# Gated delta-net preparation: key and query squares split wholly on the Vector engine, decay operands built earlier in the phase, and an explicit wait before the value transposes

A Trainium2 kernel in raw Bass, reviewed for correctness before it was run.

## The reference

~~~python
import jax, jax.numpy as jnp
from jax import lax
import numpy as np
D_MODEL = 2048
BATCH = 1
SEQ = 256
DEPTH = 1
CHUNK = 64
EPS = 1e-6
GLA_HEADS = 4
GLA_DK = 128
GLA_DV = 256
GLA_GATE_RANK = 16
GLA_GATE_TAU = 16.0
GDN_HEADS = 8
GDN_DK = 128
GDN_DV = 128
GDN_CONV = 4
MIX_WIDTH = GLA_HEADS * GLA_DV + GDN_HEADS * GDN_DV
GLA_QK = GLA_HEADS * GLA_DK
GLA_V = GLA_HEADS * GLA_DV
GDN_QK = GDN_HEADS * GDN_DK
GDN_V = GDN_HEADS * GDN_DV
SPLIT_SIZES = (GLA_QK, GLA_QK, GLA_V, GLA_GATE_RANK, GLA_V,
               GDN_QK, GDN_QK, GDN_V, GDN_HEADS, GDN_HEADS, GDN_V)
IN_COLS = sum(SPLIT_SIZES)
D_FF = ((8 * D_MODEL // 3 + 255) // 256) * 256
kernel_name = "hybrid_gla_gated_deltanet_block"
def rms_norm(x, w):
    xf = x.astype(jnp.float32)
    y = xf * lax.rsqrt(jnp.mean(xf * xf, axis=-1, keepdims=True) + EPS)
    return y * w.astype(jnp.float32)
def l2_norm(x):
    return x * lax.rsqrt(jnp.sum(x * x, axis=-1, keepdims=True) + EPS)
def to_chunks(t, n_heads):
    b, l, f = t.shape
    d = f // n_heads
    n = l // CHUNK
    return t.reshape(b, n, CHUNK, n_heads, d).transpose(1, 0, 3, 2, 4)
def from_chunks(t):
    n, b, h, c, d = t.shape
    return t.transpose(1, 0, 3, 2, 4).reshape(b, n * c, h, d)
def gla_chunked(q, k, v, log_a):
    _, b, h, c, dk = q.shape
    dv = v.shape[-1]
    causal = jnp.tril(jnp.ones((c, c), bool))
    def step(state, inp):
        qc, kc, vc, gc = inp
        cum = jnp.cumsum(gc, axis=-2)
        diff = cum[..., :, None, :] - cum[..., None, :, :]
        decay = jnp.exp(jnp.where(causal[:, :, None], diff, -jnp.inf))
        scores = jnp.einsum('bhtd,bhsd,bhtsd->bhts', qc, kc, decay)
        o = (jnp.einsum('bhts,bhsv->bhtv', scores, vc)
             + jnp.einsum('bhtd,bhdv->bhtv', qc * jnp.exp(cum), state))
        last = cum[..., -1:, :]
        state = (jnp.exp(last)[..., 0, :, None] * state
                 + jnp.einsum('bhsd,bhsv->bhdv', kc * jnp.exp(last - cum), vc))
        return state, o
    s0 = jnp.zeros((b, h, dk, dv), jnp.float32)
    _, o = lax.scan(step, s0, (q, k, v, log_a))
    return o
def gated_delta_chunked(q, k, v, g, beta):
    _, b, h, c, dk = q.shape
    dv = v.shape[-1]
    cum = jnp.cumsum(g, axis=-1)
    diff = cum[..., :, None] - cum[..., None, :]
    incl = jnp.tril(jnp.ones((c, c), bool))
    strict = jnp.tril(jnp.ones((c, c), bool), -1)
    gamma = jnp.exp(jnp.where(incl, diff, -jnp.inf))
    kb = k * beta[..., None]
    a_low = jnp.where(strict, jnp.einsum('nbhtd,nbhsd->nbhts', kb, k) * gamma, 0.0)
    eye = jnp.eye(c, dtype=a_low.dtype)
    rhs = jnp.concatenate([v * beta[..., None], kb * jnp.exp(cum)[..., None]], axis=-1)
    sol = lax.linalg.triangular_solve(eye + a_low, rhs, left_side=True, lower=True)
    u, w = sol[..., :dv], sol[..., dv:]
    attn = jnp.einsum('nbhtd,nbhsd->nbhts', q, k) * gamma
    qd = q * jnp.exp(cum)[..., None]
    kd = k * jnp.exp(cum[..., -1:] - cum)[..., None]
    g_last = jnp.exp(cum[..., -1])
    def step(state, inp):
        u_c, w_c, attn_c, qd_c, kd_c, gl = inp
        v_new = u_c - jnp.einsum('bhtk,bhkv->bhtv', w_c, state)
        o = (jnp.einsum('bhtk,bhkv->bhtv', qd_c, state)
             + jnp.einsum('bhts,bhsv->bhtv', attn_c, v_new))
        state = gl[..., None, None] * state + jnp.einsum('bhsk,bhsv->bhkv', kd_c, v_new)
        return state, o
    s0 = jnp.zeros((b, h, dk, dv), jnp.float32)
    _, o = lax.scan(step, s0, (u, w, attn, qd, kd, g_last))
    return o
def causal_depthwise_conv(x, w):
    ch = x.shape[-1]
    return lax.conv_general_dilated(
        x, w[:, None, :], window_strides=(1,), padding=[(GDN_CONV - 1, 0)],
        dimension_numbers=('NWC', 'WIO', 'NWC'), feature_group_count=ch)
def setup_inputs(seed: int = 0) -> dict:
    key = jax.random.key(seed)
    ks = jax.random.split(key, 20)
    f32 = jnp.float32
    def nrm(k, shape, scale):
        return jax.random.normal(k, shape, f32) * scale
    def gain(k, n):
        return 1.0 + 0.02 * jax.random.normal(k, (n,), f32)
    dt = jnp.exp(jax.random.uniform(ks[9], (GDN_HEADS,), f32, np.log(1e-3), np.log(1e-1)))
    dt_bias = dt + jnp.log(-jnp.expm1(-dt))
    return {
        "x": jax.random.normal(ks[0], (BATCH, SEQ, D_MODEL), f32),
        "attn_norm_w": gain(ks[1], D_MODEL),
        "w_in": nrm(ks[2], (D_MODEL, IN_COLS), D_MODEL ** -0.5),
        "gla_gate_w2": nrm(ks[3], (GLA_GATE_RANK, GLA_QK), GLA_GATE_RANK ** -0.5),
        "gla_gate_b": nrm(ks[4], (GLA_QK,), 0.01),
        "gla_norm_w": gain(ks[5], GLA_DV),
        "gdn_conv_w": nrm(ks[6], (GDN_CONV, 2 * GDN_QK + GDN_V), GDN_CONV ** -0.5),
        "gdn_a_log": jnp.log(jax.random.uniform(ks[7], (GDN_HEADS,), f32, 1.0, 16.0)),
        "gdn_dt_bias": dt_bias,
        "gdn_norm_w": gain(ks[8], GDN_DV),
        "w_out": nrm(ks[10], (MIX_WIDTH, D_MODEL), MIX_WIDTH ** -0.5),
        "ffn_norm_w": gain(ks[11], D_MODEL),
        "w_gate": nrm(ks[12], (D_MODEL, D_FF), D_MODEL ** -0.5),
        "w_up": nrm(ks[13], (D_MODEL, D_FF), D_MODEL ** -0.5),
        "w_down": nrm(ks[14], (D_FF, D_MODEL), D_FF ** -0.5),
        "final_norm_w": gain(ks[15], D_MODEL),
    }
def reference(x, attn_norm_w, w_in, gla_gate_w2, gla_gate_b, gla_norm_w, gdn_conv_w,
              gdn_a_log, gdn_dt_bias, gdn_norm_w, w_out, ffn_norm_w, w_gate, w_up,
              w_down, final_norm_w):
    f32 = jnp.float32
    bsz, seq, _ = x.shape
    h_res = x.astype(f32)
    for _layer in range(DEPTH):
        h = rms_norm(h_res, attn_norm_w)
        p = h @ w_in.astype(f32)
        idx = np.cumsum(SPLIT_SIZES)[:-1].tolist()
        (a_q, a_k, a_v, a_lr, a_gate,
         b_q, b_k, b_v, b_a, b_b, b_z) = jnp.split(p, idx, axis=-1)
        log_a = jax.nn.log_sigmoid(a_lr @ gla_gate_w2.astype(f32) + gla_gate_b.astype(f32)) / GLA_GATE_TAU
        o_a = gla_chunked(to_chunks(a_q * GLA_DK ** -0.5, GLA_HEADS), to_chunks(a_k, GLA_HEADS),
                          to_chunks(a_v, GLA_HEADS), to_chunks(log_a, GLA_HEADS))
        o_a = rms_norm(from_chunks(o_a), gla_norm_w)
        o_a = o_a.reshape(bsz, seq, GLA_V) * jax.nn.silu(a_gate)
        qkv = jax.nn.silu(causal_depthwise_conv(jnp.concatenate([b_q, b_k, b_v], -1),
                                                gdn_conv_w.astype(f32)))
        cq, ck, cv = jnp.split(qkv, [GDN_QK, 2 * GDN_QK], axis=-1)
        cq = l2_norm(cq.reshape(bsz, seq, GDN_HEADS, GDN_DK)) * GDN_DK ** -0.5
        ck = l2_norm(ck.reshape(bsz, seq, GDN_HEADS, GDN_DK))
        g = -jnp.exp(gdn_a_log.astype(f32)) * jax.nn.softplus(b_a + gdn_dt_bias.astype(f32))
        beta = jax.nn.sigmoid(b_b)
        n_ch = seq // CHUNK
        gc = g.reshape(bsz, n_ch, CHUNK, GDN_HEADS).transpose(1, 0, 3, 2)
        bc = beta.reshape(bsz, n_ch, CHUNK, GDN_HEADS).transpose(1, 0, 3, 2)
        o_b = gated_delta_chunked(to_chunks(cq.reshape(bsz, seq, GDN_QK), GDN_HEADS),
                                  to_chunks(ck.reshape(bsz, seq, GDN_QK), GDN_HEADS),
                                  to_chunks(cv, GDN_HEADS), gc, bc)
        o_b = rms_norm(from_chunks(o_b), gdn_norm_w)
        o_b = o_b.reshape(bsz, seq, GDN_V) * jax.nn.silu(b_z)
        mixed = jnp.concatenate([o_a, o_b], axis=-1)
        h_res = h_res + mixed @ w_out.astype(f32)
        hf = rms_norm(h_res, ffn_norm_w)
        ff = jax.nn.silu(hf @ w_gate.astype(f32)) * (hf @ w_up.astype(f32))
        h_res = h_res + ff @ w_down.astype(f32)
    y = rms_norm(h_res, final_norm_w)
    return y.astype(x.dtype)
_drawn_inputs = setup_inputs
def setup_inputs(seed=0):
    import zlib
    import numpy as np
    out = dict(_drawn_inputs(seed))
    spreads = {}
    factors = {'gla_gate_b': 8.0,
     'gla_norm_w': 6.693,
     'gdn_norm_w': 7.032,
     'ffn_norm_w': 4.437,
     'final_norm_w': 2.746}
    for name, (base, spread) in spreads.items():
        noise = np.random.default_rng([zlib.crc32(name.encode()), seed]).standard_normal(out[name].shape)
        drawn = base * np.exp(spread * noise) if base else spread * noise
        out[name] = __import__('jax').numpy.asarray(drawn.astype(out[name].dtype))
    for name, factor in factors.items():
        out[name] = (out[name] * factor).astype(out[name].dtype)
    return out
~~~

## The kernel before

This version passed the check below.

Parts that the change does not touch are left out, as marked.

~~~python
from contextlib import ExitStack
import concourse.bass as bass
from concourse import mybir
F32 = mybir.dt.float32
F32R = mybir.dt.float32r
ALU = mybir.AluOpType
ACT = mybir.ActivationFunctionType
AX_X = mybir.AxisListType.X
P = 128
T = 256
NB = T // P
D = 2048
KT = D // P
DFF = 5632
FT = DFF // P
EPS = 1e-6
DK = 128
GLA_HEADS, GDN_HEADS, RANK = 4, 8, 16
TAU = 16.0
TAPS = 4
BASE = 16
LOG_BASE = 4
LEVELS = 7 - LOG_BASE
BLOCKS = P // BASE
LOWER = BASE // 2
A_Q, A_K, A_V, A_LR, A_GATE = 0, 512, 1024, 2048, 2064
B_Q, B_K, B_V, B_A, B_Z = 3088, 4112, 5136, 6160, 6176
COLS = 256
UNIT = 1024
RING = 4
AHEAD = 2
PHASE_STEPS = 32
CONV_STEPS = (12, 16, 24)
POOL_STEPS = (4, 6, 8, 10)
IN_BLOCKS = [c for p in range(4) for c in (B_K + COLS * p, B_Q + COLS * p, B_V + COLS * p, B_Z + COLS * p)]
IN_BLOCKS += [c for g in range(2) for c in (A_Q + COLS * g, A_K + COLS * g, A_V + 512 * g, A_V + 512 * g + COLS)]
IN_BLOCKS += [A_GATE + COLS * h for h in range(GLA_HEADS)]
NBLK = len(IN_BLOCKS)
BLK_UNITS = KT * COLS // UNIT
NARROW = BLK_UNITS
U_OUT = 1 + NBLK * BLK_UNITS
OUT_UNITS = KT * 512 // UNIT
U_GU = U_OUT + 4 * OUT_UNITS
PAIRS = DFF // COLS
GU_UNITS = 2 * BLK_UNITS
U_DOWN = U_GU + PAIRS * GU_UNITS
DOWN_UNITS = FT * 512 // UNIT
U_END = U_DOWN + 4 * DOWN_UNITS
LAST = RING
ACT_COLS = 768
# ... lines 51 to 56 left out
def pairs_of(i):
    b = BASE << i
    return [(slice(e, e + b), slice(e + b, e + 2 * b)) for e in range(0, P, 2 * b)]
OUT_ORDER = list(range(8, KT)) + list(range(8))
def hybrid_block(nc, x, attn_norm_w, w_in, gla_gate_w2, gla_gate_b, gla_norm_w, gdn_conv_w, gdn_a_log,
# ... lines 62 to 64 left out
    with ExitStack() as ctx:
        def sb(name, words, dt=F32, stack=ctx):
            return stack.enter_context(nc.sbuf_tensor(name, [P, words], dt))
        def sem(name):
            return ctx.enter_context(nc.semaphore(name))
# ... lines 70 to 105 left out
        after, upto = msum[:, 0, :].bitcast(F32), msum[:, 8, :].bitcast(F32)
        kqv = cut(big, 0, 6, T)
        convd = cut(big, 6 * T, 6, T)
        sumsq = cut(big, 12 * T, 4, T)
        sq_hi, sq_lo = cut(mhi_t, 0, 4, T), cut(mlo_t, 0, 4, T)
        g_up_hi, g_up_lo = cut(mhi_t, 4 * T, 4, P), cut(mlo_t, 4 * T, 4, P)
        gkd = big[:, 0:2048].rearrange("p (b l t) -> p b l t", b=2, l=8)
# ... lines 113 to 167 left out
        psd = [ctx.enter_context(nc.psum_tensor(f"psd{i}", [P, 512], F32)) for i in range(2)]
        psm = [ctx.enter_context(nc.psum_tensor(f"psm{i}", [P, 512], F32)) for i in range(6)]
# ... lines 170 to 186 left out
        ones_done = sem("ones_done")
        conv_step, silu_done, sq_done = sem("conv_step"), sem("silu_done"), sem("sq_done")
        sq_hi_done, sq_lo_done, sq_added = sem("sq_hi_done"), sem("sq_lo_done"), sem("sq_added")
        nsum_ps, ln_done, rn_done, kq_normed = sem("nsum_ps"), sem("ln_done"), sem("rn_done"), sem("kq_normed")
        gu_done, decay_ps, cumb_ps, gam_done, ecum_done = (sem("gu_done"), sem("decay_ps"), sem("cumb_ps"),
                                                           sem("gam_done"), sem("ecum_done"))
        bgam_done, vT_ps, kT_ps, kk_ps, qk_ps = sem("bgam_done"), sem("vT_ps"), sem("kT_ps"), sem("kk_ps"), sem("qk_ps")
        vtok_done, ktok_done, nmat_done, attn_done, qdec_done = (sem("vtok_done"), sem("ktok_done"), sem("nmat_done"),
                                                                 sem("attn_done"), sem("qdec_done"))
# ... lines 196 to 220 left out
        def _(sp):
# ... lines 222 to 227 left out
            for b in range(NB):
                for h in range(2):
                    at = slice(h * D // 2, (h + 1) * D // 2)
                    sp.dma_start(resid[:, b, at], x_tok[:, b, at]).then_inc(x_in[2 * b + h], 16)
                if b == 0:
# ... lines 233 to 274 left out
        def _(pool):
# ... lines 276 to 323 left out
            def split_lo(u):
                pool.wait_ge(hi_done, u + 1)
                pool.wait_ge(lo_done, u)
                at = slice(slot(u) * UNIT, (slot(u) + 1) * UNIT)
                nc.gpsimd.tensor_tensor(wlo[:, at], raw[:, at], whi[:, at].bitcast(F32), ALU.subtract).then_inc(lo_done, 1)
            for p in range(4):
                for s in POOL_STEPS:
# ... lines 331 to 339 left out
        def _(act):
# ... lines 341 to 360 left out
            def rms_x(b):
                act.wait_ge(x_in[2 * b], 16)
                nc.scalar.activation(gv_t[:, 0:D // 2], resid[:, b, 0:D // 2], ACT.Square,
                                     accum_out=stat[:, 2 * b:2 * b + 1]).then_inc(ms_act, 1)
                act.wait_ge(ms_total, b + 1)
# ... lines 366 to 406 left out
                        copy(gq[:, g], two, scale=DK ** -0.5).then_inc(evicted, 1)
                    elif j == 1:
                        copy(gk[:, g], two).then_inc(evicted, 1)
                    else:
                        copy(gv[:, 2 * g + j - 2], two).then_inc(evicted, 1)
                else:
                    act.wait_ge(omix_done, 4 + b - 24)
                    nc.scalar.activation(gz, two, ACT.Silu).then_inc(evicted, 1)
                    lnexp_tables()
            def setup(s):
                if s == 11:
                    lnexp_tables()
                    act.wait_ge(tiny_in, 32)
                    nc.scalar.activation(expa, alog_b, ACT.Exp).then_inc(act_tiny, 1)
                    act.wait_ge(ab_done, 2)
                    nc.scalar.activation(tmp_a, ab[:, :, 0:8], ACT.Abs).then_inc(act_tiny, 1)
                    act.wait_ge(act_tiny, 2)
                    nc.scalar.activation(tmp_a, tmp_a, ACT.Exp, scale=-1.0).then_inc(act_tiny, 1)
                    nc.scalar.activation(tmp_b, ab[:, :, 8:16], ACT.Exp, scale=-1.0).then_inc(act_tiny, 1)
                    act.wait_ge(act_tiny, 4)
                    nc.scalar.activation(tmp_a, tmp_a, ACT.Ln, bias=ones[:, 0:1]).then_inc(act_tiny, 1)
                if s in (12, 13):
                    b = s - 12
                    act.wait_ge(logit_ps, b + 1)
                    if b:
                        act.wait_ge(loga_done, b)
                    nc.scalar.activation(gates, psm[1 + b][:, :], ACT.Abs).then_inc(lnexp, 1)
                    act.wait_ge(lnexp, 3 * b + 1)
                    nc.scalar.activation(gates2, gates, ACT.Exp, scale=-1.0).then_inc(lnexp, 1)
                    act.wait_ge(lnexp, 3 * b + 2)
                    nc.scalar.activation(gates, gates2, ACT.Ln, bias=ones[:, 0:1]).then_inc(lnexp, 1)
                if s == 16:
                    act.wait_ge(cum_ps, 1)
                    nc.scalar.activation(tiny[:, 64:96], psm[3][:, 0:32], ACT.Exp).then_inc(cum_exp, 1)
            def silu(p, s):
                j = s - 26
                act.wait_ge(conv_step, 24 * p + 8 * (j + 1))
                if p:
                    act.wait_ge(ks_ps, p)
                nc.scalar.activation(kqv[:, 2 * j:2 * j + 2, :], convd[:, 2 * j:2 * j + 2, :], ACT.Silu).then_inc(silu_done, 1)
                if j < 2:
                    act.wait_ge(silu_done, 3 * p + j + 1)
                    nc.scalar.activation(sq_hi[:, 2 * j:2 * j + 2, :], kqv[:, 2 * j:2 * j + 2, :], ACT.Square).then_inc(sq_hi_done, 1)
            def out_norm(n, ps, sum_ps, width, dv, s, s0, s1):
                if s == s0:
                    act.wait_ge(o_ps, n + 1)
                    if n:
                        act.wait_ge(on_done, n)
                    nc.scalar.activation(orms, ps, ACT.Square).then_inc(osq_done, 1)
                if s == s1:
                    act.wait_ge(osum_ps, n + 1)
                    o = orms.rearrange("p a t -> p (a t)")[:, 0:width]
                    rsqrt(o, sum_ps, o, 1.0 / dv, eps_c, oln_done, n + 1, orms_done)
            def gdn(p, s):
                n = p + 1
                if s == 1:
                    lnexp_tables()
                    act.wait_ge(nsum_ps, 2 * p + 1)
                    rsqrt(sumsq[:, 0:2], psm[0][:, :].rearrange("p (h t) -> p h t", h=2), sumsq[:, 0:2], 1.0, eps_c,
                          ln_done, 2 * p + 1, rn_done)
                    act.wait_ge(nsum_ps, 2 * p + 2)
                    rsqrt(sumsq[:, 2:4], psm[1][:, :].rearrange("p (h t) -> p h t", h=2), sumsq[:, 2:4], float(DK),
                          dk_eps_c, ln_done, 2 * p + 2, rn_done)
                if s == 2:
                    act.wait_ge(decay_ps, n)
                    act.wait_ge(cumb_ps, n)
                    nc.scalar.activation(gam, psm[4][:, :].rearrange("p (j t) -> p j t", j=4), ACT.Exp).then_inc(gam_done, 1)
                    nc.scalar.activation(ecum, psm[5][:, 0:T].rearrange("p (h t) -> p h t", h=2), ACT.Exp).then_inc(ecum_done, 1)
                if s == 3:
                    act.wait_ge(vT_ps, n)
                    copy(vtok, psm[2][:, :].rearrange("p (j t) -> p j t", j=4)).then_inc(vtok_done, 1)
                    act.wait_ge(kT_ps, n)
                    copy(ktok, psm[3][:, :].rearrange("p (j t) -> p j t", j=4)).then_inc(ktok_done, 1)
                if s == 13:
                    act.wait_ge(wT_ps, n)
                    copy(ylow, psm[2][:, :].rearrange("p (j t) -> p j t", j=4)).then_inc(y_done, 1)
                if 14 <= s < 20 and s % 2 == 0:
                    i = (s - 14) // 2
                    act.wait_ge(t1_ps, LEVELS * p + i + 1)
                    ps = psm[3][:, :].rearrange("p (j t) -> p j t", j=4)
                    if i == 0:
                        copy(t1, ps).then_inc(t1_done, 1)
                    else:
# ... lines 490 to 550 left out
            def chunk_tail(c):
                for b in range(NB):
                    act.wait_ge(res_add, 2 * c + b + 1)
                    if 2 * c + b:
                        act.wait_ge(ssq_done, 2 * c + b)
                    nc.scalar.activation(gz.rearrange("p a t -> p (a t)"), resid[:, b, 512 * c:512 * (c + 1)], ACT.Square,
                                         accum_out=stat[:, 8 + 4 * b + c:9 + 4 * b + c]).then_inc(ssq_done, 1)
            for c in range(4):
# ... lines 559 to 596 left out
            def down_square(c, b):
                act.wait_ge(res_add, 8 + 2 * c + b + 1)
                act.wait_ge(ssq_done, 8 + 2 * c + b)
                nc.scalar.activation(fgate, resid[:, b, 512 * c:512 * (c + 1)], ACT.Square,
                                     accum_out=stat[:, 8 + 4 * b + c:9 + 4 * b + c]).then_inc(ssq_done, 1)
            for c in range(4):
# ... lines 603 to 621 left out
        def _(dve):
            def split_lo(u, n=None):
                n = u if n is None else n
                dve.wait_ge(hi_done, n + 1)
                at = slice(slot(u) * UNIT, (slot(u) + 1) * UNIT)
                nc.vector.tensor_tensor(wlo[:, at], raw[:, at], whi[:, at].bitcast(F32), ALU.subtract).then_inc(lo_done, 1)
            def rms_x(b):
                dve.wait_ge(x_in[2 * b + 1], 16)
# ... lines 630 to 639 left out
            def split_hT(n):
                b, g = n % 2, n % 8 // 2
                k, at = slice(4 * g, 4 * g + 4), slice(b * P, (b + 1) * P)
                s = stage[:, n % 2, :].rearrange("p (k t) -> p k t", k=4)
                dve.wait_ge(hT_staged, 4 * n + 4)
                nc.vector.tensor_copy(hhi[:, k, at], s).then_inc(hT_hi, 1)
                dve.wait_ge(hT_hi, n + 1)
                nc.vector.tensor_tensor(hlo[:, k, at], s, hhi[:, k, at].bitcast(F32), ALU.subtract).then_inc(hT_lo, 1)
            rms_x(0)
            rms_x(1)
# ... lines 650 to 653 left out
            def setup(s):
# ... lines 655 to 663 left out
                if s in (12, 13):
                    b = s - 12
                    dve.wait_ge(lnexp, 3 * b + 3)
                    nc.vector.scalar_tensor_tensor(out=loga[:, b, :], in0=psm[1 + b][:, :], scalar=0.0, in1=gates,
                                                   op0=ALU.min, op1=ALU.subtract).then_inc(loga_done, 1)
                if s == 12:
                    dve.wait_ge(act_tiny, 5)
# ... lines 671 to 682 left out
                if s == 15:
                    dve.wait_ge(gdec_step, 5)
                    nc.vector.tensor_copy(g_hi.bitcast(F32R), gdec).then_inc(gdec_step, 1)
                    dve.wait_ge(gdec_step, 6)
                    nc.vector.tensor_tensor(g_lo.bitcast(F32R), gdec, g_hi, ALU.subtract).then_inc(gdec_step, 1)
                if s == 16:
                    dve.wait_ge(loga_done, 2)
                    nc.vector.tensor_copy(loga_hi, loga).then_inc(loga_split, 1)
                    dve.wait_ge(loga_split, 1)
                    nc.vector.tensor_tensor(loga_lo, loga, loga_hi.bitcast(F32), ALU.subtract).then_inc(loga_split, 1)
                if s == 17:
                    dve.wait_ge(cum_exp, 1)
                    dve.wait_ge(gdec_step, 5)
                    nc.vector.tensor_tensor(bsuf, beta, esuf, ALU.mult).then_inc(tiny_done, 1)
                    nc.vector.tensor_scalar(necol, ecol, -1.0, None, ALU.mult).then_inc(tiny_done, 1)
                if s == 24:
                    dve.wait_ge(mask_ready, 1)
                    nc.vector.tensor_tensor(t1[:, 0, :], ident[:, :], block_neg, ALU.mult).then_inc(eye_step, 1)
                    dve.wait_ge(eye_step, 1)
                    nc.vector.tensor_reduce(eye_neg, t1[:, 0, :].rearrange("p (n c) -> p c n", n=BLOCKS), AX_X, ALU.add)\
                        .then_inc(eye_step, 1)
            def conv(p, j):
                dve.wait_ge(evicted, evicted_after(4 * p + j))
                if p == 0 and j == 0:
                    dve.wait_ge(pad_ready, 1)
                    dve.wait_ge(vec_done, 2)
                if p:
                    dve.wait_ge(silu_done, 3 * (p - 1) + j + 1)
                tile0 = {0: 8, 1: 0, 2: 16}[j] + 2 * p
                for tap in range(TAPS):
                    for h in range(2):
                        c = 24 * tap + tile0 + h
                        src = convin[:, 2 * j + h, tap:tap + T]
                        dst = convd[:, 2 * j + h, :]
                        if tap == 0:
                            ins = nc.vector.tensor_scalar(dst, src, conv_w[:, c:c + 1], None, ALU.mult)
                        else:
                            dve.wait_ge(conv_step, 24 * p + 8 * j + 2 * tap - 1 + h)
                            ins = nc.vector.scalar_tensor_tensor(out=dst, in0=src, scalar=conv_w[:, c:c + 1], in1=dst,
                                                                 op0=ALU.mult, op1=ALU.add)
                        ins.then_inc(conv_step, 1)
            def square(p, j):
                dve.wait_ge(silu_done, 3 * p + j + 1)
                if p:
                    dve.wait_ge(kq_normed, 2 * p)
                nc.vector.tensor_tensor(sumsq[:, 2 * j:2 * j + 2], kqv[:, 2 * j:2 * j + 2], kqv[:, 2 * j:2 * j + 2],
                                        ALU.mult).then_inc(sq_done, 1)
                dve.wait_ge(sq_done, 2 * p + j + 1)
                dve.wait_ge(sq_hi_done, 2 * p + j + 1)
                nc.vector.tensor_tensor(sq_lo[:, 2 * j:2 * j + 2], sumsq[:, 2 * j:2 * j + 2],
                                        sq_hi[:, 2 * j:2 * j + 2].bitcast(F32), ALU.subtract).then_inc(sq_lo_done, 1)
            def decays(p, part):
                if p == 0:
                    dve.wait_ge(gdec_step, 7)
                    dve.wait_ge(consts_ready, 1)
                if p:
                    dve.wait_ge(bgam_done, 4 * p)
                for j in range(4):
                    h, b = divmod(j, 2)
                    g = (g_hi, g_lo)[part][:, b, 2 * p + h:2 * p + h + 1]
                    nc.vector.tensor_scalar((g_up_hi, g_up_lo)[part][:, j, :], upto, g, None, ALU.mult).then_inc(gu_done, 1)
            base_steps = 2 + 4 * (BASE - 1)
            def gdn(p, s):
                n = p + 1
                if s in (1, 2):
                    j = s - 1
                    dve.wait_ge(rn_done, 2 * p + j + 1)
                    nc.vector.tensor_tensor(kqv[:, 2 * j:2 * j + 2], kqv[:, 2 * j:2 * j + 2], sumsq[:, 2 * j:2 * j + 2],
                                            ALU.mult).then_inc(kq_normed, 1)
                if s == 2:
                    dve.wait_ge(gam_done, n)
                    for j in range(4):
                        h, b = divmod(j, 2)
                        nc.vector.scalar_tensor_tensor(out=bgam[:, j, :], in0=gam[:, j, :],
                                                       scalar=beta[:, b, 2 * p + h:2 * p + h + 1], in1=upto,
                                                       op0=ALU.mult, op1=ALU.mult).then_inc(bgam_done, 1)
                if s == 3:
                    dve.wait_ge(bgam_done, 4 * n)
                    dve.wait_ge(kk_ps, n)
                    nc.vector.tensor_tensor(nmat, psm[0][:, :].rearrange("p (j t) -> p j t", j=4), bgam, ALU.mult)\
                        .then_inc(nmat_done, 1)
                    dve.wait_ge(nmat_done, n)
                    nc.vector.tensor_tensor(t1, nmat, block_neg.unsqueeze(1).to_broadcast([P, 4, P]), ALU.mult)\
                        .then_inc(base_step, 1)
                    dve.wait_ge(base_step, base_steps * p + 1)
                    nc.vector.tensor_reduce(base_n, t1.rearrange("p j (n c) -> p j c n", n=BLOCKS), AX_X, ALU.add)\
                        .then_inc(base_n_done, 1)
                    if p == 0:
                        dve.wait_ge(eye_step, 2)
                    nc.vector.tensor_copy(base_w, eye_neg.unsqueeze(1).to_broadcast([P, 4, BASE])).then_inc(base_step, 1)
                if s == 3:
                    dve.wait_ge(base_n_done, n)
                    for i in range(2):
                        cols = slice(LOWER * i, BASE)
                        nc.vector.tensor_tensor(sel[i], base_n[:, :, cols].unsqueeze(1).to_broadcast([P, LOWER, 4, BASE - LOWER * i]),
                                                eye_neg[:, LOWER * i:LOWER * (i + 1)].unsqueeze(2).unsqueeze(3)
                                                .to_broadcast([P, LOWER, 4, BASE - LOWER * i]), ALU.mult).then_inc(sel_done, 1)
# ... lines 780 to 796 left out
                if s == 12:
# ... lines 798 to 800 left out
                    dve.wait_ge(ecum_done, n)
                    dve.wait_ge(kq_normed, 2 * n)
                    nc.vector.tensor_tensor(qdec, kqv[:, 2:4, P:T], ecum, ALU.mult).then_inc(qdec_done, 1)
                if 14 <= s < 20 and s % 2:
                    i = (s - 14) // 2
                    if i < LEVELS - 1:
                        dve.wait_ge(yd_ps, (LEVELS - 1) * p + i + 1)
                        ps = psm[5][:, :].rearrange("p (j t) -> p j t", j=4)
                        for even, odd in [(slice(0, P), slice(0, P))] if i == 0 else pairs_of(i):
                            ins = nc.vector.tensor_tensor(ylow[odd, :, even], ylow[odd, :, even], ps[odd, :, even], ALU.subtract)
                        ins.then_inc(y_done, 1)
                    dve.wait_ge(wd_ps, LEVELS * p + i + 1)
                    ps = psm[4][:, :].rearrange("p (j t) -> p j t", j=4)
                    for even, odd in [(slice(0, P), slice(0, P))] if i == 0 else pairs_of(i):
                        ins = nc.vector.tensor_tensor(wup[even, :, odd], wup[even, :, odd], ps[even, :, odd], ALU.subtract)
                    ins.then_inc(w_done, 1)
                if s == 20:
# ... lines 818 to 840 left out
                if s == 27:
                    dve.wait_ge(mix_hi, n)
                    k = slice(8 + 2 * p, 10 + 2 * p)
                    nc.vector.tensor_tensor(mlo[:, k, :], omix, mhi[:, k, :].bitcast(F32), ALU.subtract).then_inc(mix_lo, 1)
            def gla(g, s):
                for hb in range(4):
# ... lines 847 to 861 left out
                                                    mask[:, 4 * k:4 * k + 4], ALU.mult).then_inc(prod_done, 1)
                        dve.wait_ge(prod_done, 2 * n + 2)
                        if head >= 1:
                            dve.wait_ge(o_ps, 4 + max(0, head - 1))
                        nc.vector.tensor_reduce(gattn[:, h, 2 * b, :], gprod.rearrange("p l t -> p t l"), AX_X, ALU.add)\
                            .then_inc(gattn_done, 1)
                    if s == s0 + 7 and b:
                        dve.wait_ge(osq_done, 5 + head)
                        nc.vector.tensor_tensor(orms[:, 0, :], orms[:, 0, :], orms[:, 1, :], ALU.add).then_inc(sq_added, 1)
                    if s == s0 + 10 and b:
                        dve.wait_ge(orms_done, 5 + head)
                        o = orms.rearrange("p a t -> p (a t)")[:, 0:T]
                        for a in range(2):
                            ins = nc.vector.scalar_tensor_tensor(out=gon[:, head, a * T:(a + 1) * T], in0=psm[5][:, a * T:(a + 1) * T],
                                                                 scalar=gla_w[:, a:a + 1], in1=o, op0=ALU.mult, op1=ALU.mult)
                            if a:
                                ins.then_inc(on_done, 1)
            def gate(head, part):
                if part == 0:
                    dve.wait_ge(evicted, evicted_after(24 + head))
                    dve.wait_ge(on_done, 5 + head)
                    dve.wait_ge(mix_lo, 4 + head)
                    nc.vector.tensor_tensor(omix, gon[:, head, :].rearrange("p (a t) -> p a t", a=2), gz, ALU.mult)\
                        .then_inc(omix_done, 1)
                else:
                    dve.wait_ge(mix_hi, 5 + head)
                    k = slice(2 * head, 2 * head + 2)
                    nc.vector.tensor_tensor(mlo[:, k, :], omix, mhi[:, k, :].bitcast(F32), ALU.subtract).then_inc(mix_lo, 1)
            for ph in range(7):
                for s in range(PHASE_STEPS):
                    if ph == 0 and s == 8:
                        split_lo(NARROW + AHEAD)
                    if s % 2 == 0 and unit_of(ph, s) + AHEAD >= RING and not (1 <= ph <= 4 and s in POOL_STEPS):
                        if 1 <= ph <= 4 and s == POOL_STEPS[-1] + 2:
                            dve.wait_ge(lo_done, unit_of(ph, s) + AHEAD)
                        split_lo(unit_of(ph, s) + AHEAD)
                    if ph == 0:
                        setup(s)
                    if ph < 4 and s in CONV_STEPS:
                        conv(ph, CONV_STEPS.index(s))
                    if ph < 4 and s in (28, 29):
                        square(ph, s - 28)
                    if ph < 4 and s in (29, 30):
                        decays(ph, s - 29)
                    if 1 <= ph <= 4:
                        gdn(ph - 1, s)
                    if ph >= 5:
                        gla(ph - 5, s)
                    if ph == 6 and s in (9, 17, 25):
                        gate(s // 8 - 1, 0)
                    if ph == 6 and s in (11, 19, 27):
                        gate(s // 8 - 1, 1)
            def add_chunk(c, banks, units):
                dve.wait_ge(unit_used, units)
                for b in range(NB):
                    ps = banks[b]
                    nc.vector.tensor_tensor(resid[:, b, 512 * c:512 * (c + 1)], resid[:, b, 512 * c:512 * (c + 1)],
                                            ps[:, :], ALU.add).then_inc(res_add, 1)
            for c in range(4):
                for q in range(OUT_UNITS):
                    split_lo(U_OUT + OUT_UNITS * c + q + AHEAD)
                    if c == 0 and q == 0:
                        gate(3, 0)
                    if c == 0 and q == 1:
                        gate(3, 1)
                        dve.wait_ge(x_again, 32)
                    if c and q == 0:
                        add_chunk(c - 1, out_banks[c - 1], U_OUT + OUT_UNITS * c)
                    if c and q == 3:
                        for b in range(NB):
                            split_hT(8 + 2 * (c - 1) + b)
            def rms_total():
                nc.vector.tensor_reduce(stat[:, 16:18], stat[:, 8:16].rearrange("p (b c) -> p b c", b=2), AX_X, ALU.add)\
                    .then_inc(ss_done, 1)
            def gate_scale(n):
                two = fgate.rearrange("p (a t) -> p a t", a=2)
                nc.vector.tensor_tensor(two, psd[0][:, :].rearrange("p (a t) -> p a t", a=2),
                                        rb[:, :].unsqueeze(1).to_broadcast([P, 2, T]), ALU.mult).then_inc(g_scaled, 1)
            def up_and_product(n, lo_out, hi_in):
                dve.wait_ge(unit_used, n * GU_UNITS + (U_GU + GU_UNITS))
                nc.vector.tensor_tensor(fup.rearrange("p (a t) -> p a t", a=2), psd[1][:, :].rearrange("p (a t) -> p a t", a=2),
                                        rb[:, :].unsqueeze(1).to_broadcast([P, 2, T]), ALU.mult).then_inc(u_scaled, 1)
                dve.wait_ge(u_scaled, n + 1)
                dve.wait_ge(g_silu, n + 1)
                nc.vector.tensor_tensor(fprod, fup, fgate, ALU.mult).then_inc(f_done, 1)
                dve.wait_ge(f_hi, n + 1)
                nc.vector.tensor_tensor(lo_out, fprod, hi_in, ALU.subtract).then_inc(f_lo, 1)
            split_lo(U_GU + 2)
            add_chunk(3, out_banks[3], U_GU)
# ... lines 951 to 973 left out
            for c in range(4):
                for q in range(DOWN_UNITS):
# ... lines 976 to 978 left out
                    if c and q == 6:
                        dve.wait_ge(ssq_done, 8 + 2 * c)
                        dve.wait_ge(fw_in, 16)
                        cols = slice(512 * (c - 1), 512 * c)
                        for b in range(NB):
                            nc.vector.tensor_tensor(resid[:, b, cols], resid[:, b, cols], final_w[:, cols], ALU.mult)\
# ... lines 985 to 991 left out
                if c < 3:
                    add_chunk(c, down_banks[c], U_DOWN + DOWN_UNITS * (c + 1))
            cols = slice(512 * 3, D)
            for b in range(NB):
                last = (fup, fprod)[b]
# ... lines 997 to 1008 left out
        def _(pe):
# ... lines 1010 to 1030 left out
            def dense(ps, u, k0, half, tokens_on_partitions=False, signal=True):
                wh, wl = ring(whi, u, 4), ring(wlo, u, 4)
                for k in (2 * half, 2 * half + 1):
                    kt = k0 + k
                    for a in range(2):
                        o = ps[:, a * T:(a + 1) * T]
                        start, stop = kt == 0 and a == 0, kt == KT - 1
                        at = slice(a * P, (a + 1) * P)
                        if tokens_on_partitions:
                            mm(o, hhi[:, kt, at], wh[:, k, :], start, False)
# ... lines 1041 to 1047 left out
                if s == 9:
                    pe.wait_ge(evicted, 2)
                    for b in range(NB):
                        ins = nc.tensor.transpose(psm[0][:, 16 * b:16 * b + 16], lowrank[32:48, b * P:(b + 1) * P],
                                                  ident[32:48, 32:48])
                    ins.then_inc(ab_ps, 1)
                    pe.wait_ge(gate_in, 32)
                    for b in range(NB):
                        mm(psm[1 + b][:, :], lowrank[0:RANK, b * P:(b + 1) * P], w2_sb, True, False)
                        mm(psm[1 + b][:, :], ones[0:1, :], gb_sb, False, True).then_inc(logit_ps, 1)
                if s == 15:
                    pe.wait_ge(gdec_step, 5)
                    pe.wait_ge(consts_ready, 1)
                    mm(psm[3][:, 0:16], upto, gdec.rearrange("p b h -> p (b h)"))
                    mm(psm[3][:, 16:32], after, gdec.rearrange("p b h -> p (b h)")).then_inc(cum_ps, 1)
            def gdn(p, s):
                n = p + 1
                if s == 0:
                    if p:
                        pe.wait_ge(z0_done, p)
                        pe.wait_ge(s_done, p)
                    for j in range(2):
                        pe.wait_ge(sq_lo_done, 2 * p + j + 1)
                        if p == 0:
                            pe.wait_ge(ones_done, 1)
                        mm(psm[j][:, :], ones_r[:, :], sq_hi[:, 2 * j:2 * j + 2].rearrange("p h t -> p (h t)"), True, False)
                        mm(psm[j][:, :], ones_r[:, :], sq_lo[:, 2 * j:2 * j + 2].rearrange("p h t -> p (h t)"), False, True)\
                            .then_inc(nsum_ps, 1)
                if s == 1:
                    pe.wait_ge(gu_done, 8 * n)
                    if p:
                        pe.wait_ge(on_done, p)
                        pe.wait_ge(vnew_done, 2 * p)
                    for g in (g_up_hi, g_up_lo):
                        ins = mm(psm[4][:, :], msum[:, 0, :], g.rearrange("p j t -> p (j t)"), g is g_up_hi, g is g_up_lo)
                    ins.then_inc(decay_ps, 1)
                    for g in (g_up_hi, g_up_lo):
                        ins = mm(psm[5][:, 0:T].rearrange("p (h t) -> p h t", h=2), ones_r[:, :],
                                 g.rearrange("p (h b) t -> p h b t", b=2)[:, :, 1, :], g is g_up_hi, g is g_up_lo)
                    ins.then_inc(cumb_ps, 1)
                    for j in range(4):
                        h, b = divmod(j, 2)
                        ins = nc.tensor.transpose(psm[2][:, j * P:(j + 1) * P], kqv[:, 4 + h, b * P:(b + 1) * P], ident[:, :])
                    ins.then_inc(vT_ps, 1)
                if s == 3:
                    pe.wait_ge(kq_normed, 2 * p + 1)
                    for j in range(4):
                        h, b = divmod(j, 2)
                        k = kqv[:, h, b * P:(b + 1) * P]
                        ins = nc.tensor.transpose(psm[3][:, j * P:(j + 1) * P], k, ident[:, :])
                    ins.then_inc(kT_ps, 1)
                    for j in range(4):
                        h, b = divmod(j, 2)
                        k = kqv[:, h, b * P:(b + 1) * P]
                        ins = mm(psm[0][:, j * P:(j + 1) * P], k, k)
                    ins.then_inc(kk_ps, 1)
                if s == 4:
                    pe.wait_ge(kq_normed, 2 * n)
                    for j in range(4):
                        h, b = divmod(j, 2)
                        at = slice(b * P, (b + 1) * P)
                        ins = mm(psm[1][:, j * P:(j + 1) * P], kqv[:, h, at], kqv[:, 2 + h, at])
                    ins.then_inc(qk_ps, 1)
                if s == 5:
                    pe.wait_ge(ecum_done, n)
                    for i in range(2):
                        pe.wait_ge(sel_done, 2 * p + i + 1)
                        mm(psm[4 + i][:, 0:LOWER * 4 * (BASE - LOWER * i)], block_neg,
                           sel[i].rearrange("p s j t -> p (s j t)")).then_inc(rows_ps, 1)
                if s == 13:
                    pe.wait_ge(w_done, (1 + LEVELS) * p + 1)
                    pe.wait_ge(vtok_done, n)
                    for j in range(4):
                        ins = nc.tensor.transpose(psm[2][:, j * P:(j + 1) * P], wup[:, j, :], ident[:, :])
                    ins.then_inc(wT_ps, 1)
                if 14 <= s < 20:
                    i = (s - 14) // 2
                    if s % 2 == 0:
                        if i == 0:
                            pe.wait_ge(nmask_done, n)
                        pe.wait_ge(y_done, LEVELS * p + i + 1)
# ... lines 1129 to 1168 left out
                if s == 22:
                    pe.wait_ge(s_done, n)
                    for h in range(2):
                        ins = mm(psm[2][:, h * P:(h + 1) * P], kqv[:, h, P:T], state[:, h, :])
                    ins.then_inc(ks_ps, 1)
                if s == 23:
# ... lines 1175 to 1191 left out
            def gla(g, s):
                for hb in range(4):
# ... lines 1194 to 1207 left out
                    if s == s0 + 4:
# ... lines 1209 to 1214 left out
                        for lev in range(7):
                            i = lev + 1 - b
                            mm(psm[2 + lev // 4][:, (lev % 4) * P:(lev % 4 + 1) * P], gkd[:, b, i, :], gqd[:, b, i, :])
                        at = slice(b * P, (b + 1) * P)
                        ins = mm(psm[3][:, 3 * P:], gk[:, g, h, at], gq[:, g, h, at])
                        if b:
# ... lines 1221 to 1223 left out
                    if s == s0 + 7 and b:
# ... lines 1225 to 1227 left out
                        for a in range(2):
                            o = psm[5][:, a * T:(a + 1) * T]
                            c = slice(a * P, (a + 1) * P)
                            mm(o, gv[:, head, 0, c], gattn[:, h, 0:2, :].rearrange("p i t -> p (i t)"), a == 0, False)
                            ins = mm(o[:, P:T], gv[:, head, 1, c], gattn[:, h, 2, :], False, True)
# ... lines 1233 to 1259 left out
            def dense_rows(banks, u, act_hi, act_lo, tiles, first, last):
                wh, wl = ring(whi, u, 2), ring(wlo, u, 2)
                for b in range(NB):
                    at = slice(b * P, (b + 1) * P)
                    o = banks[b][:, :]
                    for k in range(2):
# ... lines 1266 to 1335 left out
            for b in range(NB):
                at = slice(b * P, (b + 1) * P)
                for q in range(DOWN_UNITS - LAST, DOWN_UNITS):
                    u = U_DOWN + 3 * DOWN_UNITS + q
# ... lines 1340 to 1346 left out
_INS = ["x", "attn_norm_w", "w_in", "gla_gate_w2", "gla_gate_b", "gla_norm_w", "gdn_conv_w", "gdn_a_log",
        "gdn_dt_bias", "gdn_norm_w", "w_out", "ffn_norm_w", "w_gate", "w_up", "w_down", "final_norm_w"]
def kernel(**inputs):
# ... lines 1350 to 1355 left out
    for name in _INS:
        a = _np.ascontiguousarray(inputs[name])
        arrays[f"in_{name}_dram"] = a
        args.append(nc.dram_tensor(f"in_{name}_dram", a.shape, _mybir.dt.from_np(a.dtype), kind="ExternalInput").ap())
    args.append(nc.dram_tensor("out_0_dram", (1, T, D), _mybir.dt.float32, kind="ExternalOutput").ap())
# ... lines 1361 to 1364 left out
~~~

## The change

The change takes the Square pass for the key and query norms off the Scalar engine. The Vector engine now squares, rounds to the high part with `tensor_copy`, and subtracts to get the low part, in three interleaved stages at steps 27 and 28. The decay operands `g_up_hi` and `g_up_lo` are built at steps 21 and 23 instead of 29 and 30, away from the crowded end of the phase, and a wait that earlier Vector waits already cover is dropped. The Tensor engine now waits directly for the value silu before it transposes the values.

~~~diff
--- before.py
+++ after.py
@@ -443,11 +443,8 @@
                 act.wait_ge(conv_step, 24 * p + 8 * (j + 1))
                 if p:
                     act.wait_ge(ks_ps, p)
                 nc.scalar.activation(kqv[:, 2 * j:2 * j + 2, :], convd[:, 2 * j:2 * j + 2, :], ACT.Silu).then_inc(silu_done, 1)
-                if j < 2:
-                    act.wait_ge(silu_done, 3 * p + j + 1)
-                    nc.scalar.activation(sq_hi[:, 2 * j:2 * j + 2, :], kqv[:, 2 * j:2 * j + 2, :], ACT.Square).then_inc(sq_hi_done, 1)
             def out_norm(n, ps, sum_ps, width, dv, s, s0, s1):
                 if s == s0:
                     act.wait_ge(o_ps, n + 1)
                     if n:
@@ -720,24 +717,26 @@
                             dve.wait_ge(conv_step, 24 * p + 8 * j + 2 * tap - 1 + h)
                             ins = nc.vector.scalar_tensor_tensor(out=dst, in0=src, scalar=conv_w[:, c:c + 1], in1=dst,
                                                                  op0=ALU.mult, op1=ALU.add)
                         ins.then_inc(conv_step, 1)
-            def square(p, j):
-                dve.wait_ge(silu_done, 3 * p + j + 1)
-                if p:
-                    dve.wait_ge(kq_normed, 2 * p)
-                nc.vector.tensor_tensor(sumsq[:, 2 * j:2 * j + 2], kqv[:, 2 * j:2 * j + 2], kqv[:, 2 * j:2 * j + 2],
-                                        ALU.mult).then_inc(sq_done, 1)
-                dve.wait_ge(sq_done, 2 * p + j + 1)
-                dve.wait_ge(sq_hi_done, 2 * p + j + 1)
-                nc.vector.tensor_tensor(sq_lo[:, 2 * j:2 * j + 2], sumsq[:, 2 * j:2 * j + 2],
-                                        sq_hi[:, 2 * j:2 * j + 2].bitcast(F32), ALU.subtract).then_inc(sq_lo_done, 1)
+            def square(p, j, part):
+                k = slice(2 * j, 2 * j + 2)
+                if part == 0:
+                    dve.wait_ge(silu_done, 3 * p + j + 1)
+                    if p:
+                        dve.wait_ge(kq_normed, 2 * p)
+                    nc.vector.tensor_tensor(sumsq[:, k], kqv[:, k], kqv[:, k], ALU.mult).then_inc(sq_done, 1)
+                if part == 1:
+                    dve.wait_ge(sq_done, 2 * p + j + 1)
+                    nc.vector.tensor_copy(sq_hi[:, k], sumsq[:, k]).then_inc(sq_hi_done, 1)
+                if part == 2:
+                    dve.wait_ge(sq_hi_done, 2 * p + j + 1)
+                    nc.vector.tensor_tensor(sq_lo[:, k], sumsq[:, k], sq_hi[:, k].bitcast(F32), ALU.subtract)\
+                        .then_inc(sq_lo_done, 1)
             def decays(p, part):
                 if p == 0:
                     dve.wait_ge(gdec_step, 7)
                     dve.wait_ge(consts_ready, 1)
-                if p:
-                    dve.wait_ge(bgam_done, 4 * p)
                 for j in range(4):
                     h, b = divmod(j, 2)
                     g = (g_hi, g_lo)[part][:, b, 2 * p + h:2 * p + h + 1]
                     nc.vector.tensor_scalar((g_up_hi, g_up_lo)[part][:, j, :], upto, g, None, ALU.mult).then_inc(gu_done, 1)
@@ -898,12 +897,18 @@
                     if ph == 0:
                         setup(s)
                     if ph < 4 and s in CONV_STEPS:
                         conv(ph, CONV_STEPS.index(s))
-                    if ph < 4 and s in (28, 29):
-                        square(ph, s - 28)
-                    if ph < 4 and s in (29, 30):
-                        decays(ph, s - 29)
+                    if ph < 4 and s == 27:
+                        square(ph, 0, 0)
+                    if ph < 4 and s == 28:
+                        square(ph, 1, 0)
+                        square(ph, 0, 1)
+                        square(ph, 1, 1)
+                        square(ph, 0, 2)
+                        square(ph, 1, 2)
+                    if ph < 4 and s in (21, 23):
+                        decays(ph, s // 2 - 10)
                     if 1 <= ph <= 4:
                         gdn(ph - 1, s)
                     if ph >= 5:
                         gla(ph - 5, s)
@@ -1084,8 +1089,9 @@
                     for g in (g_up_hi, g_up_lo):
                         ins = mm(psm[5][:, 0:T].rearrange("p (h t) -> p h t", h=2), ones_r[:, :],
                                  g.rearrange("p (h b) t -> p h b t", b=2)[:, :, 1, :], g is g_up_hi, g is g_up_lo)
                     ins.then_inc(cumb_ps, 1)
+                    pe.wait_ge(silu_done, 3 * n)
                     for j in range(4):
                         h, b = divmod(j, 2)
                         ins = nc.tensor.transpose(psm[2][:, j * P:(j + 1) * P], kqv[:, 4 + h, b * P:(b + 1) * P], ident[:, :])
                     ins.then_inc(vT_ps, 1)
~~~

## The check

The check is the build for the chip, then a run in the instruction-level simulator with its race detector on. The run must end, and the outputs must be finite and agree with the reference within bounds. The ways it can end:

A. it passes
B. a data race: two accesses to the same memory (SBUF, PSUM or DRAM) that nothing orders, a PSUM bank conflict among them
C. a semaphore race: a wait that different increments can meet, or an increment or clear that is not ordered with a wait and can change what the wait sees
D. deadlock or hang: instructions wait on each other for ever, whether the build finds the cycle, the simulator stops, or the run times out
E. NaN or inf turns up in an output or on the way
F. wrong values: finite, but they differ from the reference by more than the check allows
G. a read of memory that was never written or still holds another tile's data, or an access out of bounds
H. the build refuses the kernel: no space, an operand or instruction that the hardware rules do not allow, or a check of the builder such as low-precision accumulation
I. the chip stops the program with an error

## The review, before the run

**`kqv[:, 4:6]`, value silu to `vT` transposes.** This is the riskiest place. No Tensor wait on `silu_done` was visible before the change. The order seems to have come indirectly: `decays(p, 1)` at step 30 followed that step's `split_lo`, which waits on `hi_done`, and the Tensor engine waits `gu_done, 8 * n`. Moving `decays` to steps 21 and 23 removes that path, since silu j=2 runs at step 28. The new `pe.wait_ge(silu_done, 3 * n)` replaces it. Silu increments three times per phase, so pair p completes at 3(p+1) = 3n. The last pair needs 12, and four phases give 12.

**Other order that came with the late `gu_done`.** At step 0 the Tensor engine already waits `sq_lo_done` up to 2p+2, which is incremented at Vector step 28. That covers every Vector read of `gam`, `ecum` and the PSUM banks from the previous pair, whose last visible Vector step is 27. The waits on `on_done`, `vnew_done`, `z0_done` and `s_done` remain for the banks.

**`g_up_hi` / `g_up_lo`, overwrite after read.** The readers are the Tensor matmuls of pair p-1 at step 1 of phase p. They raise `decay_ps` and `cumb_ps`. The Scalar engine waits on both before the `gam` activation, and the Vector engine waits `gam_done, n` at step 2 and `bgam_done, 4 * n` at step 3. All of this precedes step 21 in Vector program order, so the removed `bgam_done, 4 * p` wait was redundant. The part index is 21//2-10 = 0 and 23//2-10 = 1. Counts stay at 4 per part and 8 per pair.

**Phase 0 of `decays`.** `gdec_step` reaches 7 at step 15. `consts_ready` is already needed by the Tensor engine at step 15, whose result the Vector engine waits for at step 17 through `cum_exp`. Nothing new can block there.

**`sq_hi`, new writer.** The Vector engine writes it at step 28 of phase p. The earlier Tensor read ended with `nsum_ps` 2p, then Scalar `rsqrt`, then `rn_done`, which the Vector engine waited for at step 2. For the next read, the copy raises `sq_hi_done`, `sq_lo` waits for it, and the Tensor engine waits `sq_lo_done`. Later Scalar writes of `mhi` tiles 0 to 5 follow Tensor reads that the Scalar engine has already waited on.

**`sumsq`.** The write waits `kq_normed, 2 * p`, which follows the in-place `rsqrt` and the normalisation. The copy waits `sq_done` 2p+j+1. The next `rsqrt` write comes after `nsum_ps`, so after both Vector reads.

**Semaphore counts.** `sq_done`, `sq_hi_done` and `sq_lo_done` each rise by two per phase, all from the in-order Vector engine. Waiting on an intermediate value while the next increment is in flight matches the existing `conv_step` pattern. No visible wait on these three has several possible sources.

**Deadlock.** Vector step 27 waits on Scalar step 26, and Vector step 28 on Scalar step 27. Silu needs `conv_step` from Vector step 24 or earlier and `ks_ps` from Tensor step 22. Vector step 28's own `split_lo` already depends on comparable Scalar progress. No visible wait points forward.

**Dtypes and numerics.** The F32-to-F32R `tensor_copy` is the idiom of `split_hT`. The high part is now rounded from the same product that `sq_lo` subtracts from, so the sum is at least as consistent as before. Slices are [P, 2, T] throughout.

**Least trust.** The least certain point is the unshown aliasing of `mhi_t` and `mlo_t` columns 4T to 6T. `g_up` now lives from step 21, so another temporary there during steps 21 to 29 would clash, for instance `t1` at phase 0 step 24. The visible uses give no such overlap: `t1` is read without a bitcast, unlike the F32R views, and pair outputs go to tiles 8 and above.

A 86%, B 6%, C 2%, D 2%, E 0.5%, F 2%, G 0.5%, H 1%, I 0%.

Forecast: A.

## The result

The version passed the check.

## An earlier try

An earlier version of this change failed with a data race:

~~~text
RaceCondition: Single-core race (core 0)
READ(big) without proper synchronization with prior op WRITE(big) which is Activation instruction #81, but this READ is only synchronized with Activation instructions through #80.
Prior Instruction I-1156 : ACT Activation wait:S[conv_step]>=24 out=[dt.float32@big_set+1024:[[4096, 128], [1, 512]]] in=[dt.float32@big_set+2560:[[4096, 128], [1, 512]], 0, 1, 0] func=ActivationFunctionType.Silu  update:S[silu_done]++1
Current Instruction I-4732 :  PE Matmult out=[dt.float32@psm2_set:[[512, 128], [1, 128]]] in=[dt.float32@ident_set:[[128, 128], [1, 128]], dt.float32@big_set+1024:[[4096, 128], [1, 128]]] start_tensor_calc=True stop_tensor_calc=True is_transpose=True tile_size=(128, 128) tile_position=(0, 0) 
~~~

From that version to this one:

~~~diff
--- before.py
+++ after.py
@@ -438,21 +438,18 @@
                 if s == 16:
                     act.wait_ge(cum_ps, 1)
                     nc.scalar.activation(tiny[:, 64:96], psm[3][:, 0:32], ACT.Exp).then_inc(cum_exp, 1)
             def silu(p, s):
                 j = s - 26
                 act.wait_ge(conv_step, 24 * p + 8 * (j + 1))
                 if p:
                     act.wait_ge(ks_ps, p)
                 nc.scalar.activation(kqv[:, 2 * j:2 * j + 2, :], convd[:, 2 * j:2 * j + 2, :], ACT.Silu).then_inc(silu_done, 1)
-                if j < 2:
-                    act.wait_ge(silu_done, 3 * p + j + 1)
-                    nc.scalar.activation(sq_hi[:, 2 * j:2 * j + 2, :], kqv[:, 2 * j:2 * j + 2, :], ACT.Square).then_inc(sq_hi_done, 1)
             def out_norm(n, ps, sum_ps, width, dv, s, s0, s1):
                 if s == s0:
                     act.wait_ge(o_ps, n + 1)
                     if n:
                         act.wait_ge(on_done, n)
                     nc.scalar.activation(orms, ps, ACT.Square).then_inc(osq_done, 1)
                 if s == s1:
                     act.wait_ge(osum_ps, n + 1)
                     o = orms.rearrange("p a t -> p (a t)")[:, 0:width]
@@ -715,28 +712,32 @@
                         src = convin[:, 2 * j + h, tap:tap + T]
                         dst = convd[:, 2 * j + h, :]
                         if tap == 0:
                             ins = nc.vector.tensor_scalar(dst, src, conv_w[:, c:c + 1], None, ALU.mult)
                         else:
                             dve.wait_ge(conv_step, 24 * p + 8 * j + 2 * tap - 1 + h)
                             ins = nc.vector.scalar_tensor_tensor(out=dst, in0=src, scalar=conv_w[:, c:c + 1], in1=dst,
                                                                  op0=ALU.mult, op1=ALU.add)
                         ins.then_inc(conv_step, 1)
-            def square(p, j):
-                dve.wait_ge(silu_done, 3 * p + j + 1)
-                if p:
-                    dve.wait_ge(kq_normed, 2 * p)
-                nc.vector.tensor_tensor(sumsq[:, 2 * j:2 * j + 2], kqv[:, 2 * j:2 * j + 2], kqv[:, 2 * j:2 * j + 2],
-                                        ALU.mult).then_inc(sq_done, 1)
-                dve.wait_ge(sq_done, 2 * p + j + 1)
-                dve.wait_ge(sq_hi_done, 2 * p + j + 1)
-                nc.vector.tensor_tensor(sq_lo[:, 2 * j:2 * j + 2], sumsq[:, 2 * j:2 * j + 2],
-                                        sq_hi[:, 2 * j:2 * j + 2].bitcast(F32), ALU.subtract).then_inc(sq_lo_done, 1)
+            def square(p, j, part):
+                k = slice(2 * j, 2 * j + 2)
+                if part == 0:
+                    dve.wait_ge(silu_done, 3 * p + j + 1)
+                    if p:
+                        dve.wait_ge(kq_normed, 2 * p)
+                    nc.vector.tensor_tensor(sumsq[:, k], kqv[:, k], kqv[:, k], ALU.mult).then_inc(sq_done, 1)
+                if part == 1:
+                    dve.wait_ge(sq_done, 2 * p + j + 1)
+                    nc.vector.tensor_copy(sq_hi[:, k], sumsq[:, k]).then_inc(sq_hi_done, 1)
+                if part == 2:
+                    dve.wait_ge(sq_hi_done, 2 * p + j + 1)
+                    nc.vector.tensor_tensor(sq_lo[:, k], sumsq[:, k], sq_hi[:, k].bitcast(F32), ALU.subtract)\
+                        .then_inc(sq_lo_done, 1)
             def decays(p, part):
                 if p == 0:
                     dve.wait_ge(gdec_step, 7)
                     dve.wait_ge(consts_ready, 1)
                 for j in range(4):
                     h, b = divmod(j, 2)
                     g = (g_hi, g_lo)[part][:, b, 2 * p + h:2 * p + h + 1]
                     nc.vector.tensor_scalar((g_up_hi, g_up_lo)[part][:, j, :], upto, g, None, ALU.mult).then_inc(gu_done, 1)
             base_steps = 2 + 4 * (BASE - 1)
@@ -891,20 +892,26 @@
                         split_lo(NARROW + AHEAD)
                     if s % 2 == 0 and unit_of(ph, s) + AHEAD >= RING and not (1 <= ph <= 4 and s in POOL_STEPS):
                         if 1 <= ph <= 4 and s == POOL_STEPS[-1] + 2:
                             dve.wait_ge(lo_done, unit_of(ph, s) + AHEAD)
                         split_lo(unit_of(ph, s) + AHEAD)
                     if ph == 0:
                         setup(s)
                     if ph < 4 and s in CONV_STEPS:
                         conv(ph, CONV_STEPS.index(s))
-                    if ph < 4 and s in (28, 29):
-                        square(ph, s - 28)
+                    if ph < 4 and s == 27:
+                        square(ph, 0, 0)
+                    if ph < 4 and s == 28:
+                        square(ph, 1, 0)
+                        square(ph, 0, 1)
+                        square(ph, 1, 1)
+                        square(ph, 0, 2)
+                        square(ph, 1, 2)
                     if ph < 4 and s in (21, 23):
                         decays(ph, s // 2 - 10)
                     if 1 <= ph <= 4:
                         gdn(ph - 1, s)
                     if ph >= 5:
                         gla(ph - 5, s)
                     if ph == 6 and s in (9, 17, 25):
                         gate(s // 8 - 1, 0)
                     if ph == 6 and s in (11, 19, 27):
@@ -1077,18 +1084,19 @@
                         pe.wait_ge(on_done, p)
                         pe.wait_ge(vnew_done, 2 * p)
                     for g in (g_up_hi, g_up_lo):
                         ins = mm(psm[4][:, :], msum[:, 0, :], g.rearrange("p j t -> p (j t)"), g is g_up_hi, g is g_up_lo)
                     ins.then_inc(decay_ps, 1)
                     for g in (g_up_hi, g_up_lo):
                         ins = mm(psm[5][:, 0:T].rearrange("p (h t) -> p h t", h=2), ones_r[:, :],
                                  g.rearrange("p (h b) t -> p h b t", b=2)[:, :, 1, :], g is g_up_hi, g is g_up_lo)
                     ins.then_inc(cumb_ps, 1)
+                    pe.wait_ge(silu_done, 3 * n)
                     for j in range(4):
                         h, b = divmod(j, 2)
                         ins = nc.tensor.transpose(psm[2][:, j * P:(j + 1) * P], kqv[:, 4 + h, b * P:(b + 1) * P], ident[:, :])
                     ins.then_inc(vT_ps, 1)
                 if s == 3:
                     pe.wait_ge(kq_normed, 2 * p + 1)
                     for j in range(4):
                         h, b = divmod(j, 2)
                         k = kqv[:, h, b * P:(b + 1) * P]
~~~

## Which parts matter

Each of these was run through the same check:

- the change without its part at lines 447 to 449 (from `if j < 2:`) of the kernel before: failed with a data race ("RaceCondition: Single-core race (core 0) / READ(mixhi) without proper synchronization with prior op WRITE(mixhi) which is DVE instruction #97, but this READ is only synchronized with DVE instructions through #96. / Prior Instruction I-2569 : DVE TensorCopy wait:S[sq_done]>=1 out=[dt.float32r@mixhi_set:[[4096, 128], [1, 512]]] in=[dt.float32@big_set+3072:[[4096, 128], [1, 512]]]  update:S[sq_hi_done]++1")
- the change without its part at lines 738 to 739 (from `if p:`) of the kernel before: passed the check

## Why

**Value silu to value transposes.** The earlier try decides this place. It had the moved `decays` but no Tensor wait on `silu_done`.

The tool caught a Scalar Silu with `conv_step>=24`, which is pair 0, j = 2. It wrote `big` from element 1024, which is `kqv[:, 4:6]` since 4 × 256 = 1024. A transpose into `psm2` read the same place, synchronised with Scalar instructions through #80 only, while the Silu was #81.

The kernel before showed no direct order there either, yet it passed. At step 1 the Tensor engine waits `gu_done, 8 * n`. `decays(p, 1)` then ran at step 30, after the silu's step 28 and after that step's `split_lo`, which waits on `hi_done`. With `decays` at steps 21 and 23, `gu_done` says nothing about step 28. That the old order ran through `hi_done` is an inference, because the code that raises it is not printed.

The `sq_lo_done` wait at step 0 does not help. It follows the key and query squares, which wait for `silu_done` only up to 3p + 2, and the earlier try had the same wait and still raced. The value silu is increment 3p + 3.

The new line `pe.wait_ge(silu_done, 3 * n)` asks for exactly that increment. Four pairs give 12, and the last wait is 12. There is no cycle: pair p's silu needs `ks_ps, p`, raised at Tensor step 22 of the same phase, ahead of the new wait in Tensor order. A threshold of `3 * p + 2` would leave the same race open (not run).

**One writer for `sq_hi`.** The run that kept the Scalar Square beside the new Vector copy failed on `mixhi`. With both, `sq_hi_done` rises four times per pair while the waits still count two.

The write named is the Vector TensorCopy with `S[sq_done]>=1`, that is pair 0, j = 0. The reader is not printed, but it fits the `sq_lo` subtraction for j = 0. Its wait for `sq_hi_done` 1 could be met by the Scalar increment, so it proved nothing about the copy. Its known order stops at #96, which fits the second square product, covered when the second copy waits for `sq_done` 2.

With the Square removed, the increments come from the Vector copies alone and in order, so value 2p + j + 1 names one copy. Deleting the Square is therefore part of correctness, not only a saving.

**`sq_hi` and `sq_lo` reused by the next pair.** The Tensor reads end with `nsum_ps`. The Scalar engine waits for it before `rsqrt` and then raises `rn_done`, which the Vector engine waits for at steps 1 and 2. The next copy comes at step 28.

**The dropped `bgam_done` wait.** The run that kept it also passed, so this removal is neutral. The code shows why: `gdn` at step 3 already has `dve.wait_ge(bgam_done, 4 * n)`, where n equals the p of the `decays` call later in that phase. `bgam` follows `gam_done`, and the Scalar engine raises that only after `decay_ps` and `cumb_ps`. So the Tensor reads of `g_up_hi` and `g_up_lo` are over before step 21.

**Numerics.** `sq_hi` is now rounded from the same `sumsq` that the subtraction reads, so high plus low follows one product. The pass shows that the result stays inside the bounds.

**What is not settled.** The final version without only its new Tensor wait was not run. The earlier try also had the older square code, so it is strong but not identical evidence. No run isolates the spreading of the squares over steps 27 and 28.

## On a chip

The simulator pass checks order and values, not whether the move saves time on a chip, and no timing is shown. The SBUF skill page says a Vector copy in a 2-port mode that gets the shared ports first keeps GpSimd out of them for the whole instruction; whether the new `tensor_copy` takes such a mode with its F32R output rests on nothing shown.

## The review in hindsight

The review forecast A, and it was right. The deciding step was the first paragraph: it asked what `gu_done` had been proving besides its own data. It saw that moving `decays` "removes that path", and it checked the replacement by count, 3(p+1) = 3n and 12 at the end. The earlier try failed at exactly that read.

The semaphore paragraph, "all from the in-order Vector engine", holds the other condition that a run confirmed. The review did not say what a second source for `sq_hi_done` would do.

The ranking was fair: the review called the value transposes the riskiest place, which the earlier try bears out, and kept its least trust for the aliasing of `mhi_t` and `mlo_t` columns, which rests on lines left out. The pass turned up no clash there. The deadlock line "already depends on comparable Scalar progress" rests on code that is not printed; the visible waits on `conv_step` and `ks_ps`, which the review also named, are firmer ground.

## What to carry to other kernels

When an instruction that raises a semaphore moves earlier, list everything its waiters had been covered for by the old position, not only the data it writes. Give each access left uncovered, read or write, its own wait and count the threshold, as the new `silu_done` wait does. When an operation moves to another engine but keeps its semaphore, remove the old increment in the same change, or a wait may be met by the wrong writer. Before dropping a wait, check that the same engine has already waited, earlier in its program, for the same semaphore at that value or higher with no clear between, as with `bgam_done`.
